# A change to a kernel

A Trainium2 kernel in raw Bass. Each change is traced through the code before it is run; then its result is given, and at the end why.

## The inputs

From the reference program:

~~~python
D_MODEL = 1024
BATCH = 1
SEQ = 512
DEPTH = 2
GRID_W = 64
CTX_LEN = 256
HEAD_DIM = 64
N_GROUPS = 4
MIX_WIDTH = D_MODEL
GROUP_WIDTH = MIX_WIDTH // N_GROUPS
GROUP_HEADS = GROUP_WIDTH // HEAD_DIM
Q_BLOCK = 128
ROPE_THETA = 10000.0
NORM_EPS = 1e-6
NEG_INF = -1e30
GQA_KV_HEADS = 2
MLA_Q_RANK = D_MODEL // 4
MLA_KV_RANK = D_MODEL // 8
MLA_NOPE_DIM = 64
MLA_ROPE_DIM = 32
MLA_V_DIM = GROUP_WIDTH // GROUP_HEADS
RWKV_DECAY_LORA = 64
RWKV_ICLR_LORA = 64
RWKV_GATE_LORA = 160
RWKV_GN_EPS = 64e-5
SWA_KV_HEADS = 2
WINDOW = 128
D_FF = 4 * D_MODEL
A_COLS = GROUP_WIDTH + 2 * GQA_KV_HEADS * HEAD_DIM
B_COLS = MLA_Q_RANK + MLA_KV_RANK + MLA_ROPE_DIM
C_COLS = 3 * GROUP_WIDTH + RWKV_DECAY_LORA + RWKV_ICLR_LORA + RWKV_GATE_LORA
D_COLS = GROUP_WIDTH + 2 * SWA_KV_HEADS * HEAD_DIM
IN_COLS = A_COLS + B_COLS + C_COLS + D_COLS
IN_CUTS = (A_COLS, A_COLS + B_COLS, A_COLS + B_COLS + C_COLS)
kernel_name = 'hybrid_parallel_group_flow_block'
~~~

The reference program's inputs, by name, type and shape:

~~~text
x: float32 [1, 512, 1024]
c: float32 [1, 1024]
ctx: float32 [1, 256, 1024]
c_ctx: float32 [1024]
w_mod: float32 [2, 1024, 6144]
b_mod: float32 [2, 6144]
g_pre_mix: float32 [2, 1024]
g_post_mix: float32 [2, 1024]
g_pre_mlp: float32 [2, 1024]
g_post_mlp: float32 [2, 1024]
w_in: float32 [2, 1024, 2496]
gqa_q_norm: float32 [2, 64]
gqa_k_norm: float32 [2, 64]
mla_q_norm: float32 [2, 256]
mla_kv_norm: float32 [2, 128]
mla_w_uq: float32 [2, 256, 384]
mla_w_ukv: float32 [2, 128, 512]
rwkv_mu: float32 [2, 1056]
rwkv_w0: float32 [2, 2, 256]
rwkv_w2: float32 [2, 2, 64, 256]
rwkv_a0: float32 [2, 2, 256]
rwkv_a2: float32 [2, 2, 64, 256]
rwkv_k_k: float32 [2, 2, 256]
rwkv_k_a: float32 [2, 2, 256]
rwkv_r_k: float32 [2, 4, 64]
rwkv_g2: float32 [2, 160, 256]
rwkv_ln_w: float32 [2, 256]
rwkv_ln_b: float32 [2, 256]
swa_sink: float32 [2, 4]
w_out: float32 [2, 1024, 1024]
w_mlp1: float32 [2, 1024, 4096]
w_mlp2: float32 [2, 4096, 1024]
~~~

## The kernel

This version passes the check below. Parts that the changes do not touch are left out, as marked.

~~~python
from contextlib import ExitStack
import concourse.bass as bass
from concourse import mybir
import numpy as np
ALU = mybir.AluOpType
ACT = mybir.ActivationFunctionType
AX = mybir.AxisListType
F32 = mybir.dt.float32
BF16 = mybir.dt.bfloat16
ds = bass.ds
P = 128
DM = 1024
KT = DM // P
LAT = 512
CTX = 256
TOK = LAT + CTX
NBL, NBC = LAT // P, CTX // P
NB = NBL + NBC
DEPTH = 2
NZ = 20
NMOD = 48
SLOTS = 4
SLAB = 1024
FFG = 4
F_IN = NMOD // SLOTS
F_OUT = F_IN + NZ // SLOTS
F_MLP = F_OUT + KT // SLOTS
FILLS = F_MLP + 2 * FFG * KT // SLOTS
# ... lines 29 to 56 left out
def backbone(nc, xT_d, cT_d, pcol_d, constf_d, constm_d, rope_d, wmask_d, wmod_d, win_d, wout_d, w1_d, w2_d,
             uq_d, ukv_d, w2a2_d, g2_d, ln_d, smask_d, out_d):
    with ExitStack() as ctx:
# ... lines 60 to 65 left out
        zT = sb("zT", NZ * TOK)
        slab = sb("slab", SLOTS * SLAB)
# ... lines 68 to 77 left out
        bon = sb("bon", NB * 4)
# ... lines 79 to 82 left out
        zv = zT[:, :].rearrange("p (k t) -> p k t", k=NZ)
# ... lines 84 to 97 left out
        vB, vA = wv(W_VB, NB, 256), wv(W_VA, NB, P)
        vD = wv(W_VD, 8, P)
        rope = wv(W_ROPE, 4, LAT)
        wmask = wv(W_WMASK, NBL, 384)
# ... lines 102 to 105 left out
        mix = hT[:, :].rearrange("p (b f) -> p b f", b=NB)
# ... lines 107 to 110 left out
        rs = zv[:, NZ - 1, :]
        uS = wv(W_U, 9, TOK)
        kd, gtok = wv(W_KD, 4, TOK), wv(W_G, NB, 256)
        lnw, lnb = wv(W_LN, 256), wv(W_LN + 256, 256)
        nkk, bh, cs = zv[:, 0:4, :], zv[:, 4:8, :], zv[:, 15:19, :]
        vtok = zT[:, 8 * TOK:10 * TOK].rearrange("p (b f) -> p b f", b=NB)
        bonus_in = zv[:, R_K:R_K + 2, :]
        yrev = zT[:, R_K * TOK:(R_K + 2) * TOK].rearrange("p (b f) -> p b f", b=NB)
# ... lines 119 to 142 left out
        s_slab = [sem(f"s_slab{q}") for q in range(SLOTS)]
        s_tile = [sem(f"s_tile{q}") for q in range(SLOTS)]
        s_silu = sem("s_silu")
        s_modps = sem("s_modps")
        s_modrow = sem("s_modrow")
        s_modT = sem("s_modT")
        s_gain = sem("s_gain")
        s_sq = sem("s_sq")
# ... lines 151 to 156 left out
        s_ev = sem("s_ev")
        s_ev2 = sem("s_ev2")
# ... lines 159 to 175 left out
        s_S = sem("s_S")
        s_nm = sem("s_nm")
        s_P = sem("s_P")
        s_es = sem("s_es")
        s_T = sem("s_T")
        s_pta = sem("s_pta")
        s_ptd = sem("s_ptd")
        s_O = sem("s_O")
        s_on = sem("s_on")
# ... lines 185 to 202 left out
        s_E, s_AR, s_BK, s_V = pair("s_E"), pair("s_AR"), pair("s_BK"), pair("s_V")
        s_pre, s_msk, s_tti, s_tok = pair("s_pre"), pair("s_msk"), pair("s_tti"), pair("s_tok")
        s_X, s_Xm, s_Tp, s_Tu = pair("s_X"), pair("s_Xm"), pair("s_Tp"), pair("s_Tu")
        s_W, s_Wt, s_kv, s_kve = pair("s_W"), pair("s_Wt"), pair("s_kv"), pair("s_kve")
        s_U, s_Us, s_dS, s_Sn, s_y, s_ye = pair("s_U"), pair("s_Us"), pair("s_dS"), pair("s_Sn"), pair("s_y"), pair("s_ye")
# ... lines 208 to 211 left out
        def streams(l):
            return ((NBL, 0), (NBC, NBL)) if l < DEPTH - 1 else ((NBL, 0),)
        SCAN = ((NBC, NBL), (NBL, 0))
# ... lines 215 to 240 left out
        def _(sp):
            sp.dma_start(cT[:, :], cT_d).then_inc(s_const, 16)
            sp.dma_start(pcol[:, :].rearrange("p (l n) -> p l n", l=DEPTH),
                         pcol_d.rearrange("l p n -> p l n")).then_inc(s_const, 16)
            sp.dma_start(kf[:, :], constf_d).then_inc(s_const, 16)
            used = [0]
# ... lines 247 to 253 stand in the diff
                used[0] += n // SLOTS
            for l in range(DEPTH):
                stream(wmod_d, l * NMOD, NMOD)
                if l == 0:
                    for k in range(KT):
                        sp.dma_start(xv[:, k, :], xT_d[:, k, :]).then_inc(s_x, 16)
                    sp.dma_start(zT[:, 0:NKM * P], constm_d).then_inc(s_maskraw, 16)
                stream(win_d, l * NZ, NZ)
                stream(wout_d, l * KT, KT)
                with sp.Fori(0, FFG) as i:
# ... lines 264 to 270 stand in the diff
                used[0] += 4 * FFG
            sp.wait_ge(s_xup, DEPTH * 2 * KT)
            sp.dma_start(out_d, xv[:, :, 0:LAT]).then_inc(s_out, 16)
            sp.wait_ge(s_out, 16)
# ... lines 275 to 280 stand in the diff
                    pool.dma_start(dst, src).then_inc(s_atab, 16)
                pool.memset(vD[:, 0, :], 0.0)
                pool.memset(vD[:, 5, :], 0.0).then_inc(s_pads, 1)
                pool.wait_ge(s_pair, 12 * l + 2)
                pool.memset(zv[:, D_V, 0:P], 0.0)
                pool.memset(zv[:, D_V, P + LAT:TOK], 0.0).then_inc(s_pads, 1)
                pool.wait_ge(s_pair, 12 * (l + 1))
# ... lines 288 to 296 stand in the diff
                zr = zv[:, R_R:NZ, :]
                for k in range(9):
                    pool.tensor_tensor(uS[:, k, 1:TOK - 1], zr[:, k, 0:TOK - 2], zr[:, k, 2:TOK], ALU.add)
                    ch.link(pool.tensor_copy(uS[:, k, 0:1], zr[:, k, 1:2]))
                    pool.tensor_copy(uS[:, k, LAT - 1:LAT], zr[:, k, LAT - 2:LAT - 1])
                    pool.tensor_copy(uS[:, k, LAT:LAT + 1], zr[:, k, LAT + 1:LAT + 2])
# ... lines 303 to 312 left out
                step0 = NB * l
                for n, b0 in SCAN:
                    with pool.Fori(0, n) as i:
                        ch.enter(i, 2)
                        for g in range(2):
                            r = G[g]
# ... lines 319 to 325 stand in the diff
                            pool.tensor_copy(r["vs"], zT[:, ds(vof + 8 * TOK, 256)]).then_inc(s_V[g], 1)
# ... lines 327 to 333 stand in the diff
                            pool.tensor_tensor(r["tt"], r["tt"], ident.unsqueeze(1).to_broadcast([P, 4, P]),
                                               ALU.add).then_inc(s_tti[g], 1)
                        ch.leave(n)
                    step0 = step0 + n
        @block.scalar
        def _(act):
            nc_ = nc.scalar
            def par(l, name, k=0):
                return pcol[:, l * NPC + PC[name] + k:l * NPC + PC[name] + k + 1]
            act.wait_ge(s_const, 48)
            nc_.activation(silu[:, :], cT[:, :], ACT.Sigmoid).then_inc(s_silu, 1)
# ... lines 345 to 353 stand in the diff
                    act.wait_ge(s_xup, 16 * l)
                for k in range(KT):
                    nc_.activation(sq[:, k, 0:t], src[:, k, 0:t], ACT.Square).then_inc(s_sq, 1)
            def root(n, t):
                act.wait_ge(s_ms, n + 1)
                nc_.activation(rs[:, 0:t], rs[:, 0:t], ACT.Sqrt).then_inc(s_rt, 1)
            def shifted(l, which):
                for k in range(KT):
                    act.wait_ge(s_xn, 16 * l + (8 if which == 2 else 0) + k + 1)
                    for s, a, b in segs(l, which == 2):
                        ins = nc_.activation(hv[:, k, a:b], hv[:, k, a:b], ACT.Identity,
                                             scale=gv[:, which, k, s:s + 1],
                                             bias=mv[:, (24 if which == 2 else 0) + k, s:s + 1])
# ... lines 367 to 373 stand in the diff
                squares(l, 0, xv)
                root(4 * l, TOK)
                shifted(l, 0)
# ... lines 377 to 386 stand in the diff
                    act.wait_ge(s_pss, 5 * l + n + 1)
                    nc_.activation(work[:, W_P + n * TOK:W_P + (n + 1) * TOK], ps[:, bank * 512:bank * 512 + TOK],
                                   ACT.Sqrt, scale=1.0 / width, bias=eps[:, 0:1]).then_inc(s_prt, 1)
                for n in range(12):
                    act.wait_ge(s_pair, 12 * l + n + 1)
                    o = (n % 2) * 3072
# ... lines 393 to 406 left out
                act.wait_ge(s_roped, 11 * l + 1)
                nc_.activation(kB[64:96], zv[64:96, R_MISC, :].unsqueeze(1).to_broadcast([32, 4, TOK]),
                               ACT.Copy).then_inc(s_krc, 1)
                act.wait_ge(s_roped, 11 * (l + 1))
                for n, b0 in streams(l):
                    nk = NB if b0 == 0 else NBC
# ... lines 413 to 419 stand in the diff
                        def exps(h):
                            act.wait_ge(s_nm, it * 12 + (h + 1))
                            masked = h >= 8 and b0 == 0
                            w = 640 if masked else nk * P
                            if h >= 2:
                                act.wait_ge(s_T, it * 12 + (h - 1))
                            src = prob[:, h % 2, 0:w] if masked else ps[:, (h % 2) * 1024:(h % 2) * 1024 + w]
                            nc_.activation(prob[:, h % 2, 0:w], src, ACT.Exp, bias=small[:, h:h + 1],
                                           accum_out=small[:, 16 + h:17 + h]).then_inc(s_P, 1)
# ... lines 429 to 431 left out
                        def turned(h):
# ... lines 433 to 435 left out
                            w = LAT if nk == NB else P
                            nc_.activation(probT[:, h % 2, 0:w], ps[:, 2048:2048 + w], ACT.Copy).then_inc(s_pta, 1)
# ... lines 438 to 451 left out
                for n in range(12):
                    act.wait_ge(s_rp, 12 * l + n + 1)
                    o = (n % 2) * 1024
                    if n < 2:
                        ins = nc_.activation(vtok[:, :, n * P:(n + 1) * P],
                                             ps[:, o:o + TOK].rearrange("p (b f) -> p b f", b=NB), ACT.Copy)
# ... lines 458 to 478 left out
                nc_.activation(bon[:, :], ps[:, 3584:3584 + NB * 4], ACT.Copy).then_inc(s_bon, 1)
                act.wait_ge(s_prep, 5 * l + 5)
                step0 = NB * l
                for n, b0 in SCAN:
                    with act.Fori(0, n) as i:
                        it = i + step0
# ... lines 485 to 493 stand in the diff
                                               cs[:, 2 * g + f, ds(off, P)].rearrange("p (c t) -> p c t", c=2),
                                               ACT.Exp, scale=-DECAY)
                            nc_.activation(r["ei"], cs[:, 2 * g:2 * g + 2, ds(off, P)], ACT.Exp,
                                           scale=DECAY).then_inc(s_E[g], 1)
                        for g in range(2):
                            r = G[g]
                            act.wait_ge(s_pre[g], it * 4 + 3)
                            nc_.activation(r["tok"], ps[:, g * 2048:g * 2048 + TOK].rearrange("p (a b) -> p a b", a=3),
# ... lines 502 to 508 stand in the diff
                                ins = nc_.activation(r["akv"][:, 2 * half:2 * half + 2, :],
                                                     own[:, :, 64 * half:64 * half + 64], ACT.Copy)
                            ins.then_inc(s_kve[g], 1)
                        for g in range(2):
                            r = G[g]
# ... lines 514 to 527 stand in the diff
                                if g == 0:
                                    dst = hT[64 * c:64 * c + 64, ds(bof * 1024 + 512, 256)]
                                else:
                                    dst = zT[64 * c:64 * c + 64, ds(bof * 256 + R_K * TOK, 256)]
                                for half in range(2):
                                    o = g * 2048 + (512 if half else 1024)
                                    src = ps[64 * c:64 * c + 64, o:o + 256].rearrange("p (h s i) -> p h s i", h=2, s=2)
                                    ins = nc_.activation(dst.rearrange("p (h i) -> p h i", h=4)[:, half::2, :],
                                                         src[:, :, slot, :], ACT.Copy)
                            ins.then_inc(s_ye[g], 1)
                    step0 = step0 + n
                nbk = NB if l < DEPTH - 1 else NBL
                act.wait_ge(s_rout, 2 * l + 1)
                nc_.activation(small[:, 48:48 + 4 * nbk], small[:, 48:48 + 4 * nbk], ACT.Sqrt).then_inc(s_rt, 1)
                for f in range(KT):
                    act.wait_ge(s_ot, KT * l + f + 1)
                    t = nbk * P
                    nc_.activation(oT[:, f, 0:t], ps[:, (f % 2) * 1024:(f % 2) * 1024 + t], ACT.Copy).then_inc(s_ote, 1)
# ... lines 546 to 552 stand in the diff
                root(4 * l + 1, t)
                squares(l, 2, xv)
# ... lines 555 to 563 stand in the diff
                root(4 * l + 3, t)
        @block.vector
        def _(dve):
            ch = Chain(dve, s_dve)
            V = nc.vector
            def pars(l, name, n, k=0):
# ... lines 570 to 596 left out
            for l in range(DEPTH):
# ... lines 598 to 612 left out
                dve.sem_inc(s_modT, 1)
# ... lines 614 to 635 left out
                    V.tensor_tensor(dst, x, tmp, ALU.add).then_inc(s_roped, 1)
                dve.wait_ge(s_paire, 12 * (l + 1))
                for n, b0 in streams(l):
                    nk = NB if b0 == 0 else NBC
                    win = b0 == 0
                    with dve.Fori(0, n) as i:
# ... lines 642 to 648 stand in the diff
                                dve.wait_ge(s_T, it * 12 + (h - 1))
                                V.tensor_tensor(prob[:, h % 2, 0:384], ps[:, o:o + 384],
                                                work[:, ds(i * 384 + W_WMASK, 384)], ALU.add)
                                ch.link(V.tensor_copy(prob[:, h % 2, 384:640], ps[:, o + 512:o + TOK]))
                                src = prob[:, h % 2, 0:640]
                            nm = small[:, h:h + 1]
# ... lines 655 to 660 left out
                        def turned(h):
                            dve.wait_ge(s_T, it * 12 + (h + 1))
                            if h >= 2:
                                dve.wait_ge(s_O, it * 12 + (h - 1))
                            a = LAT if win else P
                            n_ = P if h >= 8 or not win else CTX
# ... lines 667 to 673 stand in the diff
                            ch.link(V.reciprocal(sm, sm))
                            dve.wait_ge(s_O, it * 12 + (h + 1))
                            grp, hh = h // 4, h % 4
                            col = (0, 256, 768)[grp] + hh * 64
                            half = (hh % 2) if grp == 1 else hh // 2
                            o = 3072 + (h % 2) * 512 + half * 64
                            V.tensor_scalar(hT[:, ds(i * 1024 + (b0 * 1024 + col), 64)], ps[:, o:o + 64], sm, None,
                                            ALU.mult).then_inc(s_on, 1)
# ... lines 682 to 726 left out
                dve.sem_inc(s_prep, 1)
                step0 = NB * l
                for n, b0 in SCAN:
                    with dve.Fori(0, n) as i:
                        it = i + step0
                        ch.enter(i, 2 * (1 + 2))
                        for g in range(2):
                            r = G[g]
# ... lines 735 to 741 stand in the diff
                                                          src.rearrange("p (c t) -> p c t", c=2),
                                                          r["ep"][:, f, :, lo[j]:lo[j] + 64], ALU.mult)
                            ins.then_inc(s_AR[g], 1)
                        for g in range(2):
                            r = G[g]
                            m2 = mask(g, 0, 2).unsqueeze(1).to_broadcast([P, 4, 256])
# ... lines 748 to 781 left out
                        for k in range(2):
                            for g in range(2):
# ... lines 784 to 789 left out
                                V.tensor_tensor(r["u"][rows].rearrange("p (b j) i -> p b (j i)", b=2),
                                                banks2(g * 2048, P)[rows],
                                                r["uv"][rows].rearrange("p (b c) -> p b c", b=2),
                                                ALU.add).then_inc(s_Us[g], 1)
                            for g in range(2):
                                r = G[g]
                                c = k if g == 0 else 1 - k
                                end = 64 if g == 0 else 0
                                dve.wait_ge(s_dS[g], it * 2 + (k + 1))
# ... lines 799 to 805 stand in the diff
                        ch.leave(n)
# ... lines 807 to 813 stand in the diff
                v4 = vt.rearrange("p b (h i) -> p b h i", h=4)
                tmp = wv(W_SCR, NB, 256)[:, 0:nbk, :]
                t4 = tmp.rearrange("p b (h i) -> p b h i", h=4)
                mean = small[:, 72:72 + 4 * nbk]
                var = small[:, 48:48 + 4 * nbk]
# ... lines 819 to 839 left out
                post(l, 1)
                pre(l, 2)
                t = TOK if l < DEPTH - 1 else LAT
                for k in range(KT):
                    ins = V.memset(yT[:, k, 0:t], 0.0)
# ... lines 845 to 858 stand in the diff
            def mm(out, lhsT, rhs, start=True, stop=True):
                return pe.matmul(out, lhsT, rhs, start=start, stop=stop)
            fills = [0]
            def product(rhs, o, q, i, t):
                pe.wait_ge(s_slab[q], i * 16 + 16 * (fills[0] + 1))
# ... lines 864 to 878 left out
            pe.wait_ge(s_silu, 2)
            pe.wait_ge(s_const, 48)
            for l in range(DEPTH):
                t = TOK if l < DEPTH - 1 else LAT
                nbk = t // P
# ... lines 884 to 890 stand in the diff
                            k = 2 * q + j
                            ins = mm(ps[0:2, 3584:4096], silu[:, 2 * k:2 * k + 2],
# ... lines 893 to 899 stand in the diff
                pe.wait_ge(s_modT, l + 1)
                ssq(l, 0)
                pe.wait_ge(s_h, 16 * l + 8)
                with pe.Fori(0, NZ // SLOTS) as i:
# ... lines 904 to 912 stand in the diff
                for n, (first, cnt, mat, bank) in enumerate(((0, 1, bd, 0), (1, 1, bd, 2), (2, 1, bd, 4), (3, 2, ones, 6),
# ... lines 914 to 920 stand in the diff
                        for j in range(cnt):
                            ins = mm(ps[:, bank * 512 + a:bank * 512 + b], mat,
                                     work[:, (first + j) * TOK + a:(first + j) * TOK + b], j == 0, j == cnt - 1)
                    ins.then_inc(s_pss, 1)
                pe.wait_ge(s_prt, 5 * (l + 1))
                def turn(n, tile):
                    o = (n % 2) * 3072
                    for b in range(NB):
# ... lines 929 to 972 left out
                pe.wait_ge(s_pads, 2 * (l + 1))
                for n, b0 in streams(l):
                    win = b0 == 0
                    nk = NB if win else NBC
                    with pe.Fori(0, n) as i:
# ... lines 978 to 986 stand in the diff
                                q, k, rows = qb[0:96, hh, :], kB[:, hh, :], slice(0, 96)
                            else:
                                rows = slice(64 * (hh // 2), 64 * (hh // 2) + 64)
                                q = (qa, None, qd)[grp][rows, hh % 2, :]
                                k = zv[:, (A_K, None, D_K)[grp], :]
                            if win and grp == 2:
                                if hh == 0:
                                    pe.wait_ge(s_kw, i + (NBL * l + 1))
                                mm(ps[:, o:o + 384], q, kwin[rows, :])
                            elif win:
                                mm(ps[:, o:o + LAT], q, k[rows, 0:LAT])
# ... lines 998 to 1016 stand in the diff
                            if grp == 2 and win:
                                kb = [0, 1, 2, NBL, NBL + 1]
                            for j, b in enumerate(kb):
                                if grp == 0:
                                    v = vA[:, b, :]
                                elif grp == 1:
                                    v = vB[:, b, (hh // 2) * P:(hh // 2) * P + P]
                                elif win and j < 3:
                                    v = work[:, ds(i * P + (W_VD + j * P), P)]
                                else:
                                    v = vD[:, b + 2, :]
# ... lines 1028 to 1034 stand in the diff
                            turns(h)
# ... lines 1036 to 1042 stand in the diff
                for n in range(12):
                    if n >= 2:
                        pe.wait_ge(s_rpe, 12 * l + n - 1)
                    o = (n % 2) * 1024
                    if n < 2:
                        for b in range(NB):
# ... lines 1049 to 1069 left out
                for b in range(NB):
# ... lines 1071 to 1073 left out
                ins.then_inc(s_bonps, 1)
                pe.wait_ge(s_bon, l + 1)
                pe.wait_ge(s_prep, 5 * l + 5)
                step0 = NB * l
                for n, b0 in SCAN:
                    with pe.Fori(0, n) as i:
# ... lines 1080 to 1089 stand in the diff
                            ins.then_inc(s_pre[g], 1)
                            for s, h, f, rows in HEADS:
                                ins = mm(ps[:, o + 1024 + 256 * s:o + 1280 + 256 * s], r["kt"][rows, f, :],
                                         r["ar"][rows, f, :, :].rearrange("p j t -> p (j t)"))
                            ins.then_inc(s_pre[g], 1)
                        for g in range(2):
# ... lines 1096 to 1131 left out
                        for g in range(2):
# ... lines 1133 to 1137 left out
                            ins.then_inc(s_kv[g], 1)
                        for g in range(2):
# ... lines 1140 to 1148 left out
                                ins = mm(ps[:, o + P * s:o + P * (s + 1)], r["tt"][:, s, :],
                                         r["akv"][:, 2 * b:2 * b + 2, :].rearrange("p h i -> p (h i)"))
                            ins.then_inc(s_kv[g], 1)
                        for k in range(2):
                            for g in range(2):
                                r, o = G[g], g * 2048
# ... lines 1155 to 1162 stand in the diff
                                ins.then_inc(s_U[g], 1)
                            for g in range(2):
# ... lines 1165 to 1172 stand in the diff
                                    ins = mm(out, r["tok"][tr, 1, 64 * h:64 * h + 64], r["u"][tr, s, :], False, True)
                                ins.then_inc(s_dS[g], 1)
                        for g in range(2):
                            r, o = G[g], g * 2048
                            for s, h, f, rows in HEADS:
                                c = o + (512 if h % 2 else 1024) + P * f
                                out = ps[:, c:c + P]
                                two = [P, 2, 64]
                                mm(out, r["ar"][rows, f, 1, :], st[g][rows, f, :, :].rearrange("p s i -> p (s i)"), True, False)
                                mm(out, r["abr"][:, s, P:256], r["u"][:, s, :].unsqueeze(1).to_broadcast(two), False, False)
                                ins = mm(out, r["akr"][:, s, P:256],
                                         r["vs"][:, 64 * h:64 * h + 64].unsqueeze(1).to_broadcast(two), False, True)
                            ins.then_inc(s_y[g], 1)
# ... lines 1186 to 1192 stand in the diff
                    for b in range(nbk):
                        ins = pe.transpose(ps[:, (f % 2) * 1024 + b * P:(f % 2) * 1024 + (b + 1) * P],
                                           mix[:, b, f * P:(f + 1) * P], ident)
                    ins.then_inc(s_ot, 1)
# ... lines 1197 to 1203 stand in the diff
                ssq(l, 2)
                pe.wait_ge(s_h, 16 * (l + 1))
# ... lines 1206 to 1212 stand in the diff
                                ins = mm(ps[:, (k % 2) * 1024 + a:(k % 2) * 1024 + b],
                                         slab[:, q * SLAB + j * P:q * SLAB + (j + 1) * P], hv[:, j, a:b], j == 0, j == KT - 1)
                        ins.then_inc(s_tile[q], 1)
                    pe.wait_ge(s_h1, i * KT + (32 * l + KT))
# ... lines 1217 to 1225 stand in the diff
                                ins = mm(ps[:, 2048 + (k % 2) * 1024 + a:2048 + (k % 2) * 1024 + b],
                                         slab[:, q * SLAB + j * P:q * SLAB + (j + 1) * P], h1[:, j, a:b], j == 0, j == KT - 1)
                        ins.then_inc(s_tile[q], 1)
                fills[0] += 4 * FFG
                ssq(l, 3)
def constants():
# ... lines 1232 to 1239 left out
    def rotation(dim, base, size, matrix, cos, sin):
        n = dim // 4
        for part in range(2):
            ang = place[part][None, :] * inv[dim][:, None]
            for half in range(2):
                at = base + part * 2 * n + half * n
                other = base + part * 2 * n + (1 - half) * n
                cos[at:at + n] = np.cos(ang)
                sin[at:at + n] = np.sin(ang)
                for j in range(n):
                    matrix[other + j, at + j] = -1.0 if half == 0 else 1.0
# ... lines 1251 to 1258 left out
    for g in range(2):
        before = (lambda a, b: a < b) if g == 0 else (lambda a, b: a > b)
        km.append(same & before(row, col))
        km.append(same & (before(row, col) | (row == col)))
        first = (row // 2 == col // 2) & before(col, row)
        km += [first, first.T]
# ... lines 1265 to 1267 left out
    wmask = np.full((NBL, P, 384), NEG, np.float32)
    key = np.arange(384)[None, :] - P
    for b in range(NBL):
# ... lines 1271 to 1276 left out
def kernel(**inputs):
# ... lines 1278 to 1294 left out
    mod = a["w_mod"].reshape(L, SLOTS, 2, P, 12, 512).transpose(0, 4, 1, 3, 2, 5).reshape(L * NMOD, P, 1024)
# ... lines 1296 to 1327 left out
~~~

## The check

Each version is built for the chip and then run in the instruction-level simulator with its race detector on. The run must end, and the outputs must be finite and agree with the reference within bounds. A version can fail by a data race, a semaphore race, a deadlock, NaN or inf, wrong values, a read of memory that it has not written, or a refusal by the build. The simulator fills memory that was never written with NaN and refuses most reads of bytes that still belong to an earlier tile. The race detector takes semaphore waits and drains, with what follows from them, as order. Queue order serves between TensorE's matmuls and transposes, except in the row-tile case below; on another engine it does not order a compute instruction's write after an earlier compute instruction's read, whatever the distance. It also counts as data races, when nothing orders them, two engines on one PSUM bank and 32-partition quadrant, reads included; two matmuls from different row tiles of one tiling mode into one bank and quadrant; and two Pool instructions in which different Q7 cores both read or both write the same 16 partitions, the cores being counted from each operand's start partition. A wait on an engine's compute instruction covers its earlier compute instructions. Most reads of SBUF or PSUM bytes last written under another tensor's name are refused, padding included.

## Change 1, to the kernel above

~~~diff
--- before.py
+++ after.py
@@ -247,7 +247,7 @@
             def stream(src, first, n):
                 with sp.Fori(0, n // SLOTS) as i:
                     for q in range(SLOTS):
-                        sp.wait_ge(s_tile[q], used[0] + i)
+                        sp.wait_ge(s_tile[q], 1 + used[0] + i)
                         sp.dma_start(slab[:, q * SLAB:(q + 1) * SLAB],
                                      src[ds(first + i * SLOTS + q, 1), :, :].rearrange("a p n -> (a p) n")
                                      ).then_inc(s_slab[q], 16)
@@ -264,7 +264,7 @@
                     for half, src in ((0, w1_d), (1, w2_d)):
                         for k in range(KT):
                             q = k % SLOTS
-                            sp.wait_ge(s_tile[q], i * 4 + (used[0] + 2 * half + k // SLOTS))
+                            sp.wait_ge(s_tile[q], 1 + i * 4 + (used[0] + 2 * half + k // SLOTS))
                             sp.dma_start(slab[:, q * SLAB:(q + 1) * SLAB],
                                          src[ds(i * KT + (l * FFG * KT + k), 1), :, :].rearrange("a p n -> (a p) n")
                                          ).then_inc(s_slab[q], 16)
@@ -275,6 +275,9 @@
         @block.gpsimd
         def _(pool):
             ch = Chain(pool, s_pool)
+            for first in (s_S, s_ev, s_ev2, s_modrow, s_P, s_pta, s_ptd, s_on, *s_tile, *s_y, *s_kv, *s_Sn, *s_AR, *s_BK,
+                          *s_ye, *s_Us):
+                pool.sem_inc(first, 1)
             for l in range(DEPTH):
                 pool.wait_ge(s_modT, l + 1)
                 for dst, src in ((rope, rope_d), (wmask, wmask_d), (uq, uq_d[l]), (ukv, ukv_d[l])):
@@ -288,9 +291,9 @@
                 pool.wait_ge(s_roped, 11 * l + 7)
                 pool.wait_ge(s_pads, 2 * (l + 1))
                 with pool.Fori(0, NBL) as i:
-                    pool.wait_ge(s_S, (l * NB + i) * 12)
+                    pool.wait_ge(s_S, 1 + (l * NB + i) * 12)
                     pool.tensor_copy(kwin, zv[:, D_V, ds(i * P, 384)]).then_inc(s_kw, 1)
-                pool.wait_ge(s_on, 12 * (l * NB + (NB if l == 0 else NBL)))
+                pool.wait_ge(s_on, 1 + 12 * (l * NB + (NB if l == 0 else NBL)))
                 for i, (dst, src) in enumerate(((w2a2, w2a2_d[l]), (g2a, g2_d[l, :, 0:256]), (g2b, g2_d[l, 0:32, 256:512]),
                                                 (smask, smask_d))):
                     pool.dma_start(dst, src).then_inc(s_rtab, 16)
@@ -319,7 +322,7 @@
                             off = i * P + b0 * P if g == 0 else i * (-P) + (b0 + n - 1) * P
                             vof = i * 256 + b0 * 256 if g == 0 else i * (-256) + (b0 + n - 1) * 256
                             pool.wait_ge(s_E[g], i + (step0 + 1))
-                            pool.wait_ge(s_y[g], i + step0)
+                            pool.wait_ge(s_y[g], 1 + i + step0)
                             pool.tensor_tensor(r["bt"], bh[:, 2 * g:2 * g + 2, ds(off, P)], r["ei"], ALU.mult)
                             pool.tensor_tensor(r["kt"], kd[:, 2 * g:2 * g + 2, ds(off, P)], r["ei"],
                                                ALU.mult).then_inc(s_BK[g], 1)
@@ -327,7 +330,7 @@
                         for g in range(2):
                             r = G[g]
                             pool.wait_ge(s_msk[g], (i + step0) * 3 + 1)
-                            pool.wait_ge(s_kv[g], (i + step0) * 2)
+                            pool.wait_ge(s_kv[g], 1 + (i + step0) * 2)
                             ch.link(pool.tensor_tensor(
                                 r["tt"], r["abr"][:, :, 0:P],
                                 mask(g, 3).unsqueeze(1).to_broadcast([P, 4, P]), ALU.mult))
@@ -345,9 +348,9 @@
             def squares(l, which, src):
                 t = TOK if which == 0 or l < DEPTH - 1 else LAT
                 if which == 1:
-                    act.wait_ge(s_ev, 60 * l + 28)
+                    act.wait_ge(s_ev, 1 + 60 * l + 28)
                 if which == 3:
-                    act.wait_ge(s_ev2, 32 * (l + 1))
+                    act.wait_ge(s_ev2, 1 + 32 * (l + 1))
                 if which == 2:
                     act.wait_ge(s_xup, 8 * (2 * l + 1))
                 if which == 0 and l:
@@ -367,7 +370,7 @@
                     ins.then_inc(s_h, 1)
             for l in range(DEPTH):
                 with act.Fori(0, 12) as i:
-                    act.wait_ge(s_tile[3], i + (FILLS * l + 1))
+                    act.wait_ge(s_tile[3], 1 + i + (FILLS * l + 1))
                     nc_.activation(work[0:2, ds(i * 512, 512)], ps[0:2, 3584:4096], ACT.Copy).then_inc(s_modrow, 1)
                 if l == 0:
                     act.wait_ge(s_x, 16 * KT)
@@ -377,10 +380,10 @@
                 act.wait_ge(s_masks, 1)
                 with act.Fori(0, NZ // SLOTS) as i:
                     for q in range(SLOTS):
-                        act.wait_ge(s_tile[q], i + (FILLS * l + F_IN + 1))
+                        act.wait_ge(s_tile[q], 1 + i + (FILLS * l + F_IN + 1))
                         nc_.activation(zT[:, ds(i * (SLOTS * TOK) + q * TOK, TOK)],
                                        ps[:, (q % 2) * 1024:(q % 2) * 1024 + TOK], ACT.Copy).then_inc(s_ev, 1)
-                act.wait_ge(s_ev, 60 * l + NZ)
+                act.wait_ge(s_ev, 1 + 60 * l + NZ)
                 for n, tile in enumerate((A_Q, A_Q + 1, A_K, C_Q, C_Q + 1, C_KV)):
                     nc_.activation(work[:, n * TOK:(n + 1) * TOK], zv[:, tile, :], ACT.Square).then_inc(s_psq, 1)
                 for n, (width, bank) in enumerate(((64, 0), (64, 2), (64, 4), (256, 6), (128, 0))):
@@ -413,7 +416,7 @@
                     with act.Fori(0, n) as i:
                         it = i + (l * NB + b0)
                         off = i * P + b0 * P
-                        act.wait_ge(s_S, it * 12)
+                        act.wait_ge(s_S, 1 + it * 12)
                         nc_.activation(qa, zv[:, A_Q:A_Q + 2, ds(off, P)], ACT.Copy, scale=0.125)
                         nc_.activation(qd, zv[:, D_Q:D_Q + 2, ds(off, P)], ACT.Copy, scale=0.125)
                         nc_.activation(qb[0:96], qB[0:96, :, ds(off, P)], ACT.Copy, scale=96.0 ** -0.5).then_inc(s_qt, 1)
@@ -485,9 +488,9 @@
                         for g in range(2):
                             r = G[g]
                             off = i * P + b0 * P if g == 0 else i * (-P) + (b0 + n - 1) * P
-                            act.wait_ge(s_Sn[g], it * 2)
-                            act.wait_ge(s_AR[g], it)
-                            act.wait_ge(s_BK[g], it)
+                            act.wait_ge(s_Sn[g], 1 + it * 2)
+                            act.wait_ge(s_AR[g], 1 + it)
+                            act.wait_ge(s_BK[g], 1 + it)
                             lo = 1 if g == 0 else 0
                             for f in range(2):
                                 nc_.activation(r["ep"][:, f, :, lo:lo + 64],
@@ -502,7 +505,7 @@
                                            ACT.Copy).then_inc(s_tok[g], 1)
                         for g in range(2):
                             r = G[g]
-                            act.wait_ge(s_kv[g], it * 2 + 1)
+                            act.wait_ge(s_kv[g], 1 + it * 2 + 1)
                             o = g * 2048 + 1536
                             for half in range(2):
                                 own = ps[:, o + 256 * half:o + 256 * half + 256].rearrange("p (s c) -> p s c", s=2)
@@ -514,14 +517,14 @@
                             act.wait_ge(s_W[g], it + 1)
                             nc_.activation(r["wt"], ps[:, g * 2048 + 1024:g * 2048 + 1280].rearrange("p (f t) -> p f t", f=2),
                                            ACT.Copy).then_inc(s_Wt[g], 1)
-                            act.wait_ge(s_kv[g], it * 2 + 2)
+                            act.wait_ge(s_kv[g], 1 + it * 2 + 2)
                             o = g * 2048
                             for j in range(2):
                                 own = ps[:, o:o + 512].rearrange("p (f c) -> p f c", f=2)[:, :, j * 192:j * 192 + 64]
                                 ins = nc_.activation(r["uv"].rearrange("p (h c) -> p h c", h=4)[:, j::2, :], own, ACT.Copy)
                             ins.then_inc(s_kve[g], 1)
                         for g in range(2):
-                            act.wait_ge(s_y[g], it + 1)
+                            act.wait_ge(s_y[g], 1 + it + 1)
                             bof = i + b0 if g == 0 else i * (-1) + (b0 + n - 1)
                             for c in range(2):
                                 slot = c if g == 0 else 1 - c
@@ -546,7 +549,7 @@
                 t = TOK if l < DEPTH - 1 else LAT
                 with act.Fori(0, KT // SLOTS) as i:
                     for q in range(SLOTS):
-                        act.wait_ge(s_tile[q], i + (FILLS * l + F_OUT + 1))
+                        act.wait_ge(s_tile[q], 1 + i + (FILLS * l + F_OUT + 1))
                         nc_.activation(zT[:, ds(i * (SLOTS * TOK) + q * TOK, t)],
                                        ps[:, (q % 2) * 1024:(q % 2) * 1024 + t], ACT.Copy).then_inc(s_ev, 1)
                 squares(l, 1, yT)
@@ -555,9 +558,9 @@
                 root(4 * l + 2, t)
                 shifted(l, 2)
                 with act.Fori(0, FFG) as i:
-                    act.wait_ge(s_tile[3], i * 4 + (FILLS * l + F_MLP))
+                    act.wait_ge(s_tile[3], 1 + i * 4 + (FILLS * l + F_MLP))
                     for k in range(KT):
-                        act.wait_ge(s_tile[k % SLOTS], i * 4 + (FILLS * l + F_MLP + k // SLOTS + 1))
+                        act.wait_ge(s_tile[k % SLOTS], 1 + i * 4 + (FILLS * l + F_MLP + k // SLOTS + 1))
                         nc_.activation(h1[:, k, 0:t], ps[:, (k % 2) * 1024:(k % 2) * 1024 + t],
                                        ACT.Relu).then_inc(s_ev, 1)
                 squares(l, 3, yT)
@@ -642,7 +645,7 @@
                         it = i + (l * NB + b0)
                         ch.enter(i, (8 if win else 4) + 12 + 4)
                         def peak(h):
-                            dve.wait_ge(s_S, it * 12 + (h + 1))
+                            dve.wait_ge(s_S, 1 + it * 12 + (h + 1))
                             o = (h % 2) * 1024
                             src = ps[:, o:o + nk * P]
                             if h >= 8 and win:
@@ -667,7 +670,7 @@
                             V.tensor_copy(probT[:, h % 2, a:a + n_], ps[:, 2560:2560 + n_]).then_inc(s_ptd, 1)
                         def normed(h):
                             sm = small[:, 16 + h:17 + h]
-                            dve.wait_ge(s_P, it * 12 + (h + 1))
+                            dve.wait_ge(s_P, 1 + it * 12 + (h + 1))
                             if h >= 8:
                                 dve.wait_ge(s_es, it * 4 + (h - 7))
                                 ch.link(V.tensor_tensor(sm, sm, small[:, 32 + h:33 + h], ALU.add))
@@ -735,7 +738,7 @@
                             off = i * P + b0 * P if g == 0 else i * (-P) + (b0 + n - 1) * P
                             lo = (0, 1) if g == 0 else (1, 0)
                             dve.wait_ge(s_E[g], it + 1)
-                            dve.wait_ge(s_y[g], it)
+                            dve.wait_ge(s_y[g], 1 + it)
                             for f in range(2):
                                 for j, src in enumerate((nkk[:, 2 * g + f, ds(off, P)], zv[:, R_R + f, ds(off, P)])):
                                     ins = V.tensor_tensor(r["ar"][:, f, j, :].rearrange("p (c t) -> p c t", c=2),
@@ -799,7 +802,7 @@
                                 ch.link(V.tensor_tensor(s1[g], st[g][:, :, k, :], ps[:, g * 2048 + 1536:g * 2048 + 1664]
                                                         .rearrange("p (f i) -> p f i", f=2), ALU.add))
                                 if k == 1:
-                                    dve.wait_ge(s_y[g], it + 1)
+                                    dve.wait_ge(s_y[g], 1 + it + 1)
                                 V.tensor_tensor(st[g][:, :, 1 - k, :], s1[g],
                                                 r["ep"][:, :, c, end:end + 1].to_broadcast([P, 2, 64]),
                                                 ALU.mult).then_inc(s_Sn[g], 1)
@@ -807,7 +810,7 @@
                     step0 = step0 + n
                 nbk = NB if l < DEPTH - 1 else NBL
                 for g in range(2):
-                    dve.wait_ge(s_ye[g], NB * (l + 1))
+                    dve.wait_ge(s_ye[g], 1 + NB * (l + 1))
                 y = yrev[:, 0:nbk, :]
                 y4 = yrev[:, 0:nbk, :].rearrange("p b (h i) -> p b h i", h=4)
                 vt = vtok[:, 0:nbk, :]
@@ -845,14 +848,14 @@
                 ch.link(ins)
                 with dve.Fori(0, FFG) as i:
                     for k in range(KT):
-                        dve.wait_ge(s_ev, i * KT + (60 * l + NZ + KT + k + 1))
+                        dve.wait_ge(s_ev, 1 + i * KT + (60 * l + NZ + KT + k + 1))
                         V.tensor_tensor(h1[:, k, 0:t], h1[:, k, 0:t], h1[:, k, 0:t], ALU.mult).then_inc(s_h1, 1)
-                    dve.wait_ge(s_ev2, i * KT + 32 * l)
+                    dve.wait_ge(s_ev2, 1 + i * KT + 32 * l)
                     for k in range(KT):
-                        dve.wait_ge(s_tile[k % SLOTS], i * 4 + (FILLS * l + F_MLP + 2 + k // SLOTS + 1))
+                        dve.wait_ge(s_tile[k % SLOTS], 1 + i * 4 + (FILLS * l + F_MLP + 2 + k // SLOTS + 1))
                         o = 2048 + (k % 2) * 1024
                         V.tensor_tensor(yT[:, k, 0:t], yT[:, k, 0:t], ps[:, o:o + t], ALU.add).then_inc(s_ev2, 1)
-                dve.wait_ge(s_ev2, 32 * (l + 1))
+                dve.wait_ge(s_ev2, 1 + 32 * (l + 1))
                 post(l, 3)
         @block.tensor
         def _(pe):
@@ -884,7 +887,7 @@
                 if l:
                     pe.wait_ge(s_ms, 4 * l)
                 with pe.Fori(0, 12) as i:
-                    pe.wait_ge(s_modrow, i + 12 * l)
+                    pe.wait_ge(s_modrow, 1 + i + 12 * l)
                     for q in range(SLOTS):
                         pe.wait_ge(s_slab[q], i * 16 + 16 * (fills[0] + 1))
                         for j in range(2):
@@ -893,7 +896,7 @@
                                      slab[:, q * SLAB + j * 512:q * SLAB + (j + 1) * 512], k == 0, k == KT - 1)
                         ins.then_inc(s_tile[q], 1)
                 fills[0] += 12
-                pe.wait_ge(s_modrow, 12 * (l + 1))
+                pe.wait_ge(s_modrow, 1 + 12 * (l + 1))
                 for m in range(NMOD):
                     ins = pe.transpose(ps[:, 3584 + 2 * m:3586 + 2 * m], work[0:2, m * P:(m + 1) * P], ident[0:2, 0:2])
                 ins.then_inc(s_modps, 1)
@@ -904,9 +907,9 @@
                     for q in range(SLOTS):
                         tile = i * SLOTS + (60 * l + q)
                         if l or q >= 2:
-                            pe.wait_ge(s_ev, tile - 1)
+                            pe.wait_ge(s_ev, 1 + tile - 1)
                         else:
-                            pe.wait_ge(s_ev, i * SLOTS)
+                            pe.wait_ge(s_ev, 1 + i * SLOTS)
                         ins = product(hv, (q % 2) * 1024, q, i, TOK)
                         ins.then_inc(s_tile[q], 1)
                 fills[0] += NZ // SLOTS
@@ -914,7 +917,7 @@
                                                              (5, 1, ones, 0))):
                     pe.wait_ge(s_psq, 6 * l + first + cnt)
                     if n == 0:
-                        pe.wait_ge(s_ev, 60 * l + NZ)
+                        pe.wait_ge(s_ev, 1 + 60 * l + NZ)
                     if n == 4:
                         pe.wait_ge(s_prt, 5 * l + 1)
                     for a, b in ((0, LAT), (LAT, TOK)):
@@ -978,9 +981,9 @@
                         it = i + (l * NB + b0)
                         def scores(h):
                             if h >= 2:
-                                pe.wait_ge(s_P, it * 12 + (h - 1))
+                                pe.wait_ge(s_P, 1 + it * 12 + (h - 1))
                             else:
-                                pe.wait_ge(s_P, it * 12)
+                                pe.wait_ge(s_P, 1 + it * 12)
                             grp, hh = h // 4, h % 4
                             o = (h % 2) * 1024
                             if grp == 1:
@@ -998,19 +1001,19 @@
                             oc = o + LAT if win else o
                             mm(ps[:, oc:oc + CTX], q, k[rows, LAT:TOK]).then_inc(s_S, 1)
                         def turns(h):
-                            pe.wait_ge(s_P, it * 12 + (h + 1))
-                            pe.wait_ge(s_pta, it * 12 + h)
-                            pe.wait_ge(s_ptd, it * 12 + h)
+                            pe.wait_ge(s_P, 1 + it * 12 + (h + 1))
+                            pe.wait_ge(s_pta, 1 + it * 12 + h)
+                            pe.wait_ge(s_ptd, 1 + it * 12 + h)
                             for b in range(5 if win and h >= 8 else nk):
                                 c = 2048 + b * (P if win else 512)
                                 ins = pe.transpose(ps[:, c:c + P],
                                                    prob[:, h % 2, b * P:(b + 1) * P], ident)
                             ins.then_inc(s_T, 1)
                         def output(h):
-                            pe.wait_ge(s_pta, it * 12 + (h + 1))
-                            pe.wait_ge(s_ptd, it * 12 + (h + 1))
+                            pe.wait_ge(s_pta, 1 + it * 12 + (h + 1))
+                            pe.wait_ge(s_ptd, 1 + it * 12 + (h + 1))
                             if h >= 2:
-                                pe.wait_ge(s_on, it * 12 + (h - 1))
+                                pe.wait_ge(s_on, 1 + it * 12 + (h - 1))
                             grp, hh = h // 4, h % 4
                             o = 3072 + (h % 2) * 512
                             kb = list(range(NB)) if win else list(range(NBL, NB))
@@ -1028,7 +1031,7 @@
                                 ins = mm(ps[:, o:o + P], probT[:, h % 2, j * P:(j + 1) * P], v, j == 0, j == len(kb) - 1)
                             ins.then_inc(s_O, 1)
                         pe.wait_ge(s_qt, it + 1)
-                        pe.wait_ge(s_on, it * 12)
+                        pe.wait_ge(s_on, 1 + it * 12)
                         scores(0)
                         scores(1)
                         for h in range(12):
@@ -1036,7 +1039,7 @@
                             if h < 10:
                                 scores(h + 2)
                             output(h)
-                pe.wait_ge(s_on, 12 * (l * NB + (NB if l == 0 else NBL)))
+                pe.wait_ge(s_on, 1 + (12 * (l * NB + (NB if l == 0 else NBL))))
                 pe.wait_ge(s_shift, 9 * (l + 1))
                 pe.wait_ge(s_gate, 2 * l + 1)
                 pe.wait_ge(s_rtab, 64 * (l + 1))
@@ -1080,10 +1083,10 @@
                         it = i + step0
                         for g in range(2):
                             r, o = G[g], g * 2048
-                            pe.wait_ge(s_AR[g], it + 1)
-                            pe.wait_ge(s_BK[g], it + 1)
-                            pe.wait_ge(s_ye[g], it)
-                            pe.wait_ge(s_Sn[g], it * 2)
+                            pe.wait_ge(s_AR[g], 1 + it + 1)
+                            pe.wait_ge(s_BK[g], 1 + it + 1)
+                            pe.wait_ge(s_ye[g], 1 + it)
+                            pe.wait_ge(s_Sn[g], 1 + it * 2)
                             for s, h, f, rows in HEADS:
                                 ins = mm(ps[:, o + 256 * s:o + 256 * s + 256], r["bt"][rows, f, :],
                                          r["ar"][rows, f, :, :].rearrange("p j t -> p (j t)"))
@@ -1155,8 +1158,8 @@
                                 if k == 0:
                                     pe.wait_ge(s_Wt[g], it + 1)
                                     pe.wait_ge(s_kve[g], it * 2 + 2)
-                                pe.wait_ge(s_Sn[g], it * 2 + k)
-                                pe.wait_ge(s_Us[g], it * 2 + k)
+                                pe.wait_ge(s_Sn[g], 1 + it * 2 + k)
+                                pe.wait_ge(s_Us[g], 1 + it * 2 + k)
                                 for s, h, f, rows in HEADS:
                                     c = o + 512 * (s // 2) + 64 * (s % 2)
                                     ins = mm(ps[:, c:c + 64], r["wt"][rows, f, :], st[g][rows, f, k, :])
@@ -1165,8 +1168,8 @@
                                 r, o = G[g], g * 2048
                                 c = k if g == 0 else 1 - k
                                 tr = slice(64 * c, 64 * c + 64)
-                                pe.wait_ge(s_Us[g], it * 2 + (k + 1))
                                 pe.wait_ge(s_const, 48)
+                                pe.wait_ge(s_Us[g], 1 + it * 2 + (k + 1))
                                 for s, h, f, rows in HEADS:
                                     out = ps[rows, o + 1536 + 64 * f:o + 1600 + 64 * f]
                                     mm(out, r["tok"][tr, 2, 64 * h:64 * h + 64], r["vs"][tr, 64 * h:64 * h + 64], True, False)
@@ -1186,7 +1189,7 @@
                     step0 = step0 + n
                 pe.wait_ge(s_rout, 2 * (l + 1))
                 for g in range(2):
-                    pe.wait_ge(s_Sn[g], 2 * NB * (l + 1))
+                    pe.wait_ge(s_Sn[g], 1 + 2 * NB * (l + 1))
                 for f in range(KT):
                     if f >= 2:
                         pe.wait_ge(s_ote, KT * l + f - 1)
@@ -1197,7 +1200,7 @@
                 pe.wait_ge(s_ote, KT * (l + 1))
                 with pe.Fori(0, KT // SLOTS) as i:
                     for q in range(SLOTS):
-                        pe.wait_ge(s_ev, i * SLOTS + (60 * l + NZ + q - 1))
+                        pe.wait_ge(s_ev, 1 + i * SLOTS + (60 * l + NZ + q - 1))
                         product(oT, (q % 2) * 1024, q, i, t).then_inc(s_tile[q], 1)
                 fills[0] += KT // SLOTS
                 ssq(l, 1)
@@ -1206,7 +1209,7 @@
                 with pe.Fori(0, FFG) as i:
                     for k in range(KT):
                         q = k % SLOTS
-                        pe.wait_ge(s_ev, i * KT + (60 * l + NZ + KT + k - 1))
+                        pe.wait_ge(s_ev, 1 + i * KT + (60 * l + NZ + KT + k - 1))
                         pe.wait_ge(s_slab[q], i * 64 + 16 * (fills[0] + k // SLOTS + 1))
                         for a, b in ((0, LAT), (LAT, TOK)) if t == TOK else ((0, LAT),):
                             for j in range(KT):
@@ -1217,9 +1220,9 @@
                     for k in range(KT):
                         q = k % SLOTS
                         if k >= 2:
-                            pe.wait_ge(s_ev2, i * KT + (32 * l + k - 1))
+                            pe.wait_ge(s_ev2, 1 + i * KT + (32 * l + k - 1))
                         else:
-                            pe.wait_ge(s_ev2, i * KT + 32 * l)
+                            pe.wait_ge(s_ev2, 1 + i * KT + 32 * l)
                         pe.wait_ge(s_slab[q], i * 64 + 16 * (fills[0] + 2 + k // SLOTS + 1))
                         for a, b in ((0, LAT), (LAT, TOK)) if t == TOK else ((0, LAT),):
                             for j in range(KT):
~~~

### Trace

1. Hunks in order.
- sp `stream`: wait on `s_tile[q]` gains 1. MLP stream: same.
- pool: 16 names (`s_S, s_ev, s_ev2, s_modrow, s_P, s_pta, s_ptd, s_on`, four `s_tile`, pairs `s_y, s_kv, s_Sn, s_AR, s_BK, s_ye, s_Us`) each get `pool.sem_inc(first, 1)` before the layer loop.
- pool: waits on `s_S`, `s_on`, `s_y`, `s_kv` gain 1.
- act: `s_ev` and `s_ev2` in `squares`; `s_tile` in the modulation, input, output and MLP loops; `s_ev` after the input loop; `s_S`; `s_Sn, s_AR, s_BK`; `s_kv` twice; `s_y`.
- dve: `s_S`, `s_P`, `s_y` twice, `s_ye`, `s_ev`, `s_ev2` twice, `s_tile`.
- pe: `s_modrow` twice; `s_ev` in the input, pair-norm, output and MLP code; `s_P, s_pta, s_ptd, s_on`; `s_AR, s_BK, s_ye, s_Sn`; `s_Sn, s_Us`; the `s_Us` wait moves below `s_const`; the final `s_Sn`; `s_ev2`.
- No buffer, bank, shape or operand changes.

2. Start-up. SP waits `1 + used[0] + i`, which is 1 for `s_tile[0]` at layer 0, trip 0. Does anything supply it? The pool loop does, and no wait precedes that loop in the pool block. The modulation trip 0 then goes: SP fills four slabs, PE waits `s_modrow` >= 1 (pool supplied it), PE raises `s_tile[q]` to 2, ACT waits `1 + i + (FILLS * l + 1)` = 2 on `s_tile[3]`, copies, and raises `s_modrow` to 2. On trip 1 PE waits 2 and SP waits 2. On trip 11 PE waits 12, ACT waits 13 and makes `s_modrow` 13, and the closing wait `1 + 12 * (l + 1)` = 13 is met. No cycle appears here.

3. Can a PE increment and the pool increment both meet one wait on `s_tile[q]`? PE increments `s_tile[q]` only after `s_slab[q]` reaches 16, which needs SP to pass `s_tile[q]` >= 1, which only the pool increment can give. So the pool increment always comes first, and from there PE alone counts.

4. The same question for the eight semaphores before `s_tile` in the list: can ACT raise `s_ev` before pool does? ACT's first `s_ev` increment follows a PE product, which follows a slab fill, which follows pool's `s_tile[0]`. Pool issues `s_S` through `s_on` before that, and here a wait on Pool's `sem_inc` of `s_tile[0]` covers its earlier `sem_inc`s. The first increments of `s_modrow` (ACT), `s_S` (PE), `s_P` and `s_pta` (ACT), `s_ptd`, `s_on` and `s_ev2` (DVE) all lie downstream of the same slab fills. Each is ordered after the seed.

5. The pairs come after `s_tile` in the pool order, so the slab chain does not cover them. Is `s_AR` ordered? DVE increments it after `s_E[g]` >= it + 1, and ACT raises `s_E[g]` only past `s_AR[g]` >= 1 and `s_BK[g]` >= 1, both from pool at trip 0. `s_Us` is the last pair listed. PE waits `s_BK[g]` >= 2, whose second increment is pool's own `tensor_tensor` far later in its stream, so it covers all seeds. PE's `s_kv`, `s_y`, and DVE's `s_Us`, `s_Sn` (after `s_dS` from PE), and ACT's `s_ye` (after `s_y` >= 2) follow that. `s_BK` itself is incremented by pool alone. This closes the semaphore-race suspicion.

6. Input tiles. PE waits `1 + tile - 1` with tile = 4i + 60l + q. For l = 0, i = 0, q = 0 and 1 the wait is 1, the seed. For q = 2 it is 2, that is one real copy, freeing bank pair 0. For q = 3 it is 3. For i = 4, q = 3 tile is 19 and the wait is 19, that is 18 copies, freeing tile 17 in the same half. ACT's closing wait is 1 + 20 = 21, seed plus 20 copies. Layer 1 adds 60, which is 20 + 8 + 32 increments per layer. Consistent.

7. Output and MLP. Output q = 0, i = 0 waits 1 + 19 = 20: 19 copies. MLP group 0, k = 0 waits 1 + 27 = 28: 27 evacuations, as the copy of tile 26 used the same half. DVE waits 1 + 28 + k + 1 for relu k. `s_ev2`: PE's k = 0 waits 1 + 8i, DVE waits 1 + 8i for its own additions, and the last wait is 1 + 32(l + 1) = 33 after 32 additions. ACT's `squares(l, 3)` waits 33 as well. SP's MLP wait for half 1, k = 7, i = 3 at layer 0 is 1 + 12 + used + 3, the seed plus all fills up to the one it replaces, as `4 * FFG` = 16 fills per slab give.

8. Attention. `it` = 0: PE waits `s_on` >= 1 and `s_P` >= 1 (seeds), does scores 0 and 1, making `s_S` 3. DVE `peak(0)` waits 2, `peak(1)` waits 3. Turns h waits `s_P` >= h + 2, `s_pta` and `s_ptd` >= h + 1; at h = 0 the last two are seeds. `output(0)` waits both >= 2. `scores(2)` waits `1 + it * 12 + 1` = 2, the exponential of head 0. `output(11)` waits `s_on` >= 11, which is ten real normalisations. The next `it` waits 13. Pool's `kwin` copy at i = 1 waits `s_S` >= 13. Final waits are 1 + 72 in layer 0 and 1 + 12 * 10 in layer 1, and 6 + 4 blocks give 72 + 48. All hold. `s_T`, `s_O`, `s_nm`, `s_qt` and `s_kw` are not seeded and their waits keep their values.

9. Scan. `it` = 0: PE waits `s_ye` >= 1 and `s_Sn` >= 1 (seeds), `s_AR` and `s_BK` >= 2. ACT waits `s_kv` >= 2 and >= 3 for the first and second products, pool waits `s_kv` >= 1 + 2(i + step0) for the previous trip's two. In the k loop PE waits `s_Sn`, `s_Us` >= 1 + k, then `s_Us` >= 2 + k. DVE waits `s_y` >= 1 + it at the start, >= it + 2 at k = 1; PE's `s_y` needs `s_Us` and the `s_Sn` of k = 0, not that of k = 1, so no cycle is added. End: `s_ye` >= 1 + 6(l + 1), `s_Sn` >= 1 + 12(l + 1), matching 6 trips.

10. Does moving `s_Us` below `s_const` change order? Both waits still stand before the matmuls reading `r["u"]`, and `s_const` >= 48 was already met before the layers. Harmless.

11. Is any printed wait on a seeded name left unshifted? A pass over all printed waits finds none. Unprinted stretches (rotary code, `post`, parts of the scan) could hold a wait on a seeded name; those lines are left out and nothing printed points to one there.

12. Operand legality: `1 + i + ...` puts an integer before a loop value, a form already present in `l * NB + i`. `sem_inc` is already used on DVE. The Trainium skill's overview states that compute semaphores step by 1, which the seeds do.

13. Forecast: every seed is ordered before the true producer's first increment, and every printed wait is raised by exactly that seed. The riskiest place is a pair seeded after `s_tile`; PE's wait `s_BK[g]` >= 1 + it + 1 closes it. The remaining doubt is an unseen unshifted wait. The version is forecast to pass.

Verdict before the run: it passes the check (chance of passing: 90 in 100).

### Result

The version passed the check.

## Why change 1 passed

A near version failed with a data race:

~~~text
RaceCondition: Single-core race (core 0)
READ(zT) without proper synchronization with prior op WRITE(zT) which is Activation instruction #477, but this READ is only synchronized with Activation instructions through #476.
Prior Instruction I-1920 : ACT Activation out=[dt.float32@zT_set:R[Activation_tmp_1918][[15360, 128], [1, 768]]] in=[dt.float32@ps_set+1024:[[4096, 128], [1, 768]], 0, 1, 0] func=ActivationFunctionType.Copy  update:S[s_ev]++1
Current Instruction I-1931 : ACT Activation out=[dt.float32@zT_set+11520:[[15360, 128], [1, 768]]] in=[dt.float32@zT_set+5376:[[15360, 128], [1, 768]], 0, 1, 0] func=ActivationFunctionType.Square  update:S[s_sq]++1
~~~

From that version to this one:

~~~diff
--- before.py
+++ after.py
@@ -294,5 +294,5 @@
                     pool.wait_ge(s_S, 1 + (l * NB + i) * 12)
                     pool.tensor_copy(kwin, zv[:, D_V, ds(i * P, 384)]).then_inc(s_kw, 1)
-                pool.wait_ge(s_on, 12 * (l * NB + (NB if l == 0 else NBL)))
+                pool.wait_ge(s_on, 1 + 12 * (l * NB + (NB if l == 0 else NBL)))
                 for i, (dst, src) in enumerate(((w2a2, w2a2_d[l]), (g2a, g2_d[l, :, 0:256]), (g2b, g2_d[l, 0:32, 256:512]),
                                                 (smask, smask_d))):
@@ -349,7 +349,7 @@
                 t = TOK if which == 0 or l < DEPTH - 1 else LAT
                 if which == 1:
-                    act.wait_ge(s_ev, 60 * l + 28)
+                    act.wait_ge(s_ev, 1 + 60 * l + 28)
                 if which == 3:
-                    act.wait_ge(s_ev2, 32 * (l + 1))
+                    act.wait_ge(s_ev2, 1 + 32 * (l + 1))
                 if which == 2:
                     act.wait_ge(s_xup, 8 * (2 * l + 1))
~~~

Each seeded count starts one high, so every consumer's threshold must rise by one. The riskiest places are waits on a last increment, where one missing unit leaves one instruction uncovered.

The output loop shows it. Before `squares(l, 1, yT)` in layer 0, `s_ev` holds 1 seed plus 20 input copies plus 8 output copies, 29 in all. The line `act.wait_ge(s_ev, 1 + 60 * l + 28)` asks for exactly 29, so the copy of output tile 7 is covered.

The near version asked for `60 * l + 28`, which is met with 27 real copies. Its message fits: the prior I-1920 writes zT from `ps_set+1024`, the half used by odd q, and I-1931 squares `zT_set+5376`, which is 7 * 768, tile 7. Synchronisation reaches only #476, and the write is #477. Copy and square are both ScalarE instructions.

The rule is the checker's, and the message applies it: queue order on ScalarE does not order the read after the write; the wait must. The diff also raises by one the `s_ev2` wait in `squares` and pool's closing `s_on` wait; neither was run alone, and the message names neither. Seed ordering holds because pool seeds before its first wait, and `s_tile` and `s_BK` carry it onward.

On a chip. No chip run of this version is shown, and a pass in the simulator leaves that open.

The trace in hindsight. The forecast was right. Steps 2 to 5 decided that the seeds cannot race the real increments, and steps 6 to 9 that the shifted counts agree; the recounts hold, for example 1 + 72 + 48 for `s_on` at the end of layer 1. The near version's line, the `s_ev` wait in `squares` for `which == 1`, got no number of its own: of the two waits in `squares` that the change shifts, step 7 worked only the `s_ev2` one, and step 11 covered the rest with one general sweep. The due value is 29 in layer 0. Step 11's doubt about left-out lines is settled by the pass for this check. Step 13 named the paired seeds as riskiest, while the near run broke at a final count.

To carry over. When semaphores are given a starting increment, recompute every wait on each of them, above all those that wait for a loop's last increment, including a wait by the same engine that made the increments.
